# A change to a kernel

A Trainium2 kernel in Tile. Each change is traced through the code before it is run; then its result is given, and at the end why.

## The inputs

From the reference program:

~~~python
D_MODEL = 1024
BATCH = 1
SEQ = 512
DEPTH = 2
GRID_W = 64
CTX_LEN = 256
ROPE_DIM = 64
ROPE_BASE = 10000.0
EPS = 1e-6
HG_HEADS = 4
HG_DIM = 128
HG_W = HG_HEADS * HG_DIM
MLA_HEADS = 4
MLA_NOPE = 128
MLA_ROPE = ROPE_DIM
MLA_V = 128
MLA_Q_RANK = 384
MLA_KV_RANK = 256
DA_HEADS = 4
DA_DIM = ROPE_DIM
DA_V = 2 * DA_DIM
RT_HEADS = 4
RT_K = ROPE_DIM
RT_V = 128
MLP_HIDDEN = 4 * D_MODEL
CHUNK = 64
Q_BLOCK = 128
ADA_STD = 0.5
N_EVEN = (DEPTH + 1) // 2
N_ODD = DEPTH // 2
A_SPLITS = (HG_W, HG_W, HG_W, HG_W, HG_W, MLA_Q_RANK, MLA_KV_RANK, MLA_ROPE)
C_SPLITS = (DA_HEADS * 2 * DA_DIM, DA_HEADS * 2 * DA_DIM, DA_HEADS * DA_V,
            RT_HEADS * RT_K, RT_HEADS * RT_K, RT_HEADS * RT_V, RT_HEADS * RT_V)
A_IN = sum(A_SPLITS)
C_IN = sum(C_SPLITS)
MIX_W = HG_W + MLA_HEADS * MLA_V
kernel_name = "hybrid_hgrn2_mla_diffattn_retnet_dit"
~~~

The reference program's inputs, by name, type and shape:

~~~text
x: float32 [1, 512, 1024]
c: float32 [1, 1024]
ctx: float32 [1, 256, 1024]
c_ctx: float32 [1024]
ada_w: float32 [2, 1024, 6144]
ada_b: float32 [2, 6144]
norm_w: float32 [2, 2, 1024]
w_o: float32 [2, 1024, 1024]
mlp_w1: float32 [2, 1024, 4096]
mlp_w2: float32 [2, 4096, 1024]
a_w_in: float32 [1, 1024, 3264]
hg_lb: float32 [1, 2, 512]
hg_norm: float32 [1, 128]
mla_q_norm: float32 [1, 384]
mla_kv_norm: float32 [1, 256]
mla_w_uq: float32 [1, 384, 768]
mla_w_ukv: float32 [1, 256, 1024]
mla_qk_q: float32 [1, 192]
mla_qk_k: float32 [1, 192]
c_w_in: float32 [1, 1024, 3072]
da_lambda: float32 [1, 4, 64]
da_qk_q: float32 [1, 64]
da_qk_k: float32 [1, 64]
da_subln: float32 [1, 128]
rt_decay: float32 [1, 2, 4]
rt_norm: float32 [1, 128]
~~~

## The kernel

This version passes the check below. Parts that the changes do not touch are left out, as marked.

~~~python
import math
from contextlib import ExitStack
from itertools import islice
import numpy as np
import concourse.bass as bass
import concourse.tile as tile
from concourse import mybir
from concourse.masks import make_identity
from concourse._compat import with_exitstack
F32 = mybir.dt.float32
F32R = mybir.dt.float32r
I32 = mybir.dt.int32
# ... lines 13 to 16 left out
P = 128
D = 1024
KT = 8
NC = 256
NL = 512
T = NC + NL
NT = T // P
CTX, LAT = 1, 0
BOTH = (CTX, LAT)
ONLY = (LAT,)
SIZE = {CTX: NC, LAT: NL}
TILES = {CTX: (0, 1), LAT: (2, 3, 4, 5)}
# ... lines 29 to 35 stand in the diff
def chain(*gens):
    for g in gens:
        yield from g
def steps(items):
    for cost, fn in items:
        fn()
        yield cost
class Duo:
    def __init__(self, t):
        self.t = t
    def at(self, j, s):
        return self.t[s][:, j, :]
    def tok(self, j, i):
        s, k = seg_of(i)
        return self.t[s][:, j, k * P:(k + 1) * P]
class Plane:
    def __init__(self, duo, j):
        self.duo, self.j = duo, j
    def at(self, s):
        return self.duo.at(self.j, s)
    def tok(self, i):
        return self.duo.tok(self.j, i)
class Kernel:
    def __init__(self, ctx, tc, a):
        self.tc, self.nc, self.a = tc, tc.nc, a
        ec = ctx.enter_context
        self.cp = ec(tc.tile_pool(name="const", bufs=1))
        self.wp = ec(tc.tile_pool(name="weights", bufs=1))
        self.tp = ec(tc.tile_pool(name="work", bufs=1))
# ... lines 65 to 82 stand in the diff
        return self.tp.tile([P, NL], F32, tag="p", name=self.uid("p"), bufs=7)[:, :n]
    def duo(self, dt=F32, segs=BOTH):
        t = {}
        if CTX in segs:
# ... lines 87 to 93 stand in the diff
        self.clock += cost
        while self.clock >= self.pace:
            self.clock -= self.pace
            next(self.background, None)
# ... lines 98 to 109 stand in the diff
                done[i] += c
                self.tick(c)
    def braid(self, main, fill, ratio):
        gens, done, wait, seen = [iter(main), iter(fill)], [0.0, 0.0], [None, None], set()
        while gens[0] is not None or gens[1] is not None:
# ... lines 115 to 121 stand in the diff
                if c[0] == "set":
                    seen.add(c[1])
                else:
                    wait[i] = c[1]
            else:
                done[i] += c
                self.tick(c)
    def load(self, name, shape, dt=F32):
# ... lines 130 to 143 left out
        self.adab = self.load("ada_b", (P, 2, 48))
        self.normw = self.load("norm_w", (P, 2, 2, KT))
# ... lines 146 to 152 left out
        self.pv = self.load("pvec", (P, 20))
# ... lines 154 to 158 left out
    def weight(self, src, n=P):
        nc, cols = self.nc, src.shape[-1]
        per = 512 // n
        pieces = {}
        def get(part, k):
            c = k // per
# ... lines 165 to 172 stand in the diff
            return pieces[c][part][:, (k % per) * n:(k % per + 1) * n]
        return get
# ... lines 175 to 179 left out
    def linear(self, w, xs, segs, evac, cut=None):
        nk = len(xs)
        for s in segs:
# ... lines 183 to 190 left out
            yield (nk - (cut or 0)) * 3 * SIZE[s] / 2400
    def linears(self, items, xs, segs, ready):
# ... lines 193 to 199 stand in the diff
                for (w, _), o in zip(items, outs):
                    for j, (wp, xp) in enumerate(PASSES):
                        self.nc.tensor.matmul(o, lhsT=w(wp, k), rhs=xs[k].at(xp, s),
                                              start=(k == 0 and j == 0), stop=(k == nk - 1 and j == 2))
# ... lines 204 to 231 stand in the diff
    def split_scaled(self, hi, lo, src, w):
        self.nc.scalar.activation(hi, src, AF.Identity, scale=w)
        self.nc.vector.scalar_tensor_tensor(lo, src, w, hi.bitcast(F32), op0=ALU.mult, op1=ALU.subtract)
    def rsqrt(self, m, cols):
# ... lines 236 to 239 left out
        for _ in range(3):
            nc.vector.tensor_mul(t, y, y)
            nc.vector.scalar_tensor_tensor(t, t, -0.5, m, op0=ALU.mult, op1=ALU.mult)
            nc.vector.scalar_tensor_tensor(y, t, 1.5, y, op0=ALU.add, op1=ALU.mult)
# ... lines 244 to 250 stand in the diff
            x = planes[s].rearrange("p (t g i) -> p g t i", g=4, i=32)
            for g in range(4):
# ... lines 253 to 259 stand in the diff
    def rstd(self, st, n, eps=EPS, epscol=None):
        m = self.small(tuple(st.shape[1:]))
        if epscol is None:
            self.nc.vector.tensor_scalar(m, st, 1.0 / n, eps, op0=ALU.mult, op1=ALU.add)
        else:
            self.nc.vector.scalar_tensor_tensor(m, st, 1.0 / n, epscol, op0=ALU.mult, op1=ALU.add)
# ... lines 266 to 278 stand in the diff
        for s in segs:
            acc[s] = self.tmp(SIZE[s])
# ... lines 281 to 288 left out
    def norm_apply(self, h, x, A, sh, s, bc, ks=range(KT)):
        nc = self.nc
        for k in ks:
            t = self.tmp(SIZE[s])
            hi, lo = h[k].at(0, s), h[k].at(1, s)
# ... lines 294 to 307 stand in the diff
        return h, gen()
    def last_linear(self, w, xs, segs, ev, x):
        bc = {}
        gen = self.linear(w, xs, segs, ev, 3)
        for s in segs:
            self.tick(next(gen))
            if s == LAT and CTX in segs:
# ... lines 315 to 324 stand in the diff
        s = self.small((2, KT))
        nc.scalar.activation(s, self.cmod, AF.Sigmoid)
        self.cc = self.cp.tile([P, KT, 32], F32, tag="cc", name="cc")
        nc.vector.memset(self.cc, 0.0)
        for r in range(2):
# ... lines 330 to 364 stand in the diff
        nc.vector.tensor_sub(d, self.lbr, self.lbr)
# ... lines 366 to 382 left out
    def gated_out(self, o, G, s, out):
        nc = self.nc
        f = TILES[s][0]
        sq, t = self.tmp(SIZE[s]), self.tmp(SIZE[s])
# ... lines 387 to 398 stand in the diff
        return o[:, :n]
    def hg_proj(self, hd, h, st):
        nc = self.nc
        a = self.a["w_in0"]
        FF, KK = st["FF"], st["KK"] = self.duo(), self.duo()
# ... lines 404 to 412 left out
        QQ, AG = st["QQ"], st["AG"] = self.duo(), self.duo()
# ... lines 414 to 424 left out
    def hg_levels(self, st):
        nc, view = self.nc, self.view
        FF, KK, QQ, AG = (st[x] for x in ("FF", "KK", "QQ", "AG"))
        U = {CTX: self.cx(), LAT: self.lat()}
        dec = {s: self.small(2 * SIZE[s] // P, tag=f"dec{s}", bufs=2) for s in BOTH}
        cur = {s: (FF.t[s], 0, SIZE[s], 0) for s in BOTH}
        for lv in range(7):
            b = 1 << lv
            for s in BOTH:
                n = SIZE[s]
# ... lines 435 to 441 stand in the diff
                nb = n // (2 * b)
# ... lines 443 to 450 left out
                A = AG.at(0, s)
                nc.vector.copy_predicated(A.rearrange("p (a b) -> p a b", a=nch),
# ... lines 453 to 463 stand in the diff
            yield SIZE[s] / P * 0.22
    def hg_tail(self, hd, st, v, out):
        nc = self.nc
        QQ, AG, KX, dec = (st[x] for x in ("QQ", "AG", "KX", "dec"))
        vh = lambda c: v(c)[:, hd * P:(hd + 1) * P]
        S = {}
        S8, S2 = self.lat(shape=(P, 8, P)), self.tmp(NC)
        room = [S8[:, i, :] for i in range(8)] + [S2[:, i * P:(i + 1) * P] for i in range(2)]
        prev = [None, None]
        for c2 in zip((0, 1, 2, 3, 4, 5), (1, 0, 5, 4, 3, 2)):
            for d, c in enumerate(c2):
                if prev[d] is not None:
# ... lines 476 to 482 stand in the diff
                    nc.vector.tensor_copy(new, o[:, :P])
                else:
                    s, j = seg_of(c)
                    i = d * (SIZE[s] // P) + j
                    nc.vector.scalar_tensor_tensor(new, prev[d], dec[s][:, i:i + 1], o[:, :P], op0=ALU.mult, op1=ALU.add)
# ... lines 488 to 494 stand in the diff
                    if (d, c) in S:
                        mm.append((S[d, c], QQ.tok(1 - d, c)))
# ... lines 497 to 504 stand in the diff
        nc.vector.stream_shuffle(a, x, SHUF)
# ... lines 506 to 508 left out
    def softmax2(self, jobs, segs, sc):
# ... lines 510 to 521 stand in the diff
                if s == LAT:
                    nc.vector.reduce_max(mx[:, nb - 1, j:j + 1], tiles[j][s], axis=AX.X)
            if s == CTX:
                nc.vector.reduce_max(mx[:, 0, :], oc.rearrange("p (j n) -> p j n", j=2), axis=AX.X)
        neg = self.small(2)
# ... lines 527 to 540 left out
        if nb > 1:
            tot = self.small(2)
# ... lines 543 to 558 stand in the diff
        return pt
    def pv_mm(self, o, v, pt):
        nk = len(pt)
        for k in range(nk):
            for j, (x, z) in enumerate(PASSES):
                self.nc.tensor.matmul(o, lhsT=v(x, k), rhs=pt[k][z], start=(k == 0 and j == 0),
# ... lines 565 to 571 stand in the diff
    def mla_pre(self, h, st):
# ... lines 573 to 589 left out
        sq = {s: self.tmp(SIZE[s]) for s in BOTH}
# ... lines 591 to 595 left out
        nc.vector.tensor_scalar(self.ekr, self.stats(sq, BOTH, rows=64), 1.0 / 192, EPS,
                                op0=ALU.mult, op1=ALU.add)
        self.rope(kr[LAT])
        ckv = st["ckv"] = [self.duo(F32R) for _ in range(2)]
# ... lines 600 to 616 left out
    def mla_prep(self, hd, st):
        nc, a = self.nc, self.a
        cq, ckv, kr = st["cq"], st["ckv"], st["kr"]
        scale = (128 + 64) ** -0.5
# ... lines 621 to 628 stand in the diff
                nc.scalar.activation(qr[s], z, AF.Identity, scale=self.pv[:, 7:8])
                nc.scalar.activation(sq[s], z, AF.Square)
# ... lines 631 to 639 left out
        qrp, krp, eq = st["rope", pr]
        b0, b1 = 64 * hh, 64 * hh + 64
        qn, kp = self.duo(F32R), self.duo(F32R)
        kw, sk = [{s: self.tmp(SIZE[s]) for s in BOTH} for _ in range(2)]
# ... lines 644 to 663 left out
        sc = self.small(NT, tag="sc", bufs=3)
        nc.vector.tensor_scalar(sc, rq, scale, None, op0=ALU.mult)
        yield 2.0
        st["qk", hd] = (qn, kp, qrp, krp, sc, self.small(NT, tag="rs", bufs=3))
    def mla_scores(self, hd, qi, ksegs, st, job):
        qn, kp, qrp, krp, sc, rs = st["qk", hd]
        b0, b1 = 64 * (hd % 2), 64 * (hd % 2) + 64
        terms = []
        for i, j in PASSES:
            terms.append((lambda q, i=i: qn.tok(i, q), lambda s, j=j: kp.at(j, s)))
            terms.append((lambda q, i=i: qrp.tok(i, q)[b0:b1], lambda s, j=j: krp.at(j, s)[b0:b1]))
        job["p"], tot = self.softmax2([(terms, qi), (terms, qi + 1)], ksegs, sc[:, qi:qi + 2])
        self.nc.vector.reciprocal(rs[:, qi:qi + 2], tot)
# ... lines 677 to 688 stand in the diff
        nc.scalar.copy(bc, b[:, :NC])
        s, k = seg_of(qi)
        nc.vector.tensor_mul(y[4 + hd].at(s)[:, k * P:(k + 2) * P], o, bc)
    def mla_jobs(self, hd, st, y):
        jobs = []
        for qi, ksegs, c in ((2, BOTH, 1.0), (4, BOTH, 1.0), (0, (CTX,), 0.33)):
            job = {}
            jobs.append(((3.9 * c, lambda qi=qi, ksegs=ksegs, job=job: self.mla_scores(hd, qi, ksegs, st, job)),
                         (3.3 * c, lambda qi=qi, ksegs=ksegs, job=job: self.mla_values(hd, qi, ksegs, st, job, y))))
        return jobs
    def da_lambda(self):
# ... lines 700 to 710 left out
        nc.vector.tensor_scalar(self.nlam, d, -LAM_INIT, None, op0=ALU.add)
        self.subw = self.sp.tile([P, 1], F32, tag="subw", name="subw")
# ... lines 713 to 721 stand in the diff
            nc.scalar.activation(sq, z, AF.Square)
        yield from self.linear(self.weight(a["w_in1"][hd]), h, ONLY, ev)
# ... lines 724 to 735 stand in the diff
            nc.scalar.activation(sk[s], z, AF.Square)
        yield from self.linear(self.weight(a["w_in1"][4 + hd]), h, BOTH, ev)
# ... lines 738 to 740 left out
        for s in BOTH:
            f, n = TILES[s][0], len(TILES[s])
            rx = self.tmp(SIZE[s])
            nc.vector.tensor_copy(rx.rearrange("p (n c d) -> p n c d", c=2, d=64),
                                  rk[:, 2 * f:2 * (f + n)].rearrange("p (n c) -> p n c", c=2).unsqueeze(3)
# ... lines 746 to 761 stand in the diff
        nc.vector.reciprocal(r, tot[:, 1:2])
        nc.vector.scalar_tensor_tensor(w1, r, self.nlam, tot[:, 0:1], op0=ALU.mult, op1=ALU.mult)
        nc.vector.scalar_tensor_tensor(ecol[:, i:i + 1], tot[:, 0:1], EPS, tot[:, 0:1], op0=ALU.mult, op1=ALU.mult)
        for s in BOTH:
            nc.vector.scalar_tensor_tensor(p0[s], p1[s], w1, p0[s], op0=ALU.mult, op1=ALU.add)
# ... lines 767 to 778 stand in the diff
        if qi == 4:
            r = self.rstd(self.stats({LAT: sq}, ONLY), P, epscol=st["ecol", hd])
            nc.vector.tensor_mul(y[hd].at(LAT), t, self.rows(r, LAT, 2))
    def da_jobs(self, hd, st, y):
        job = {}
        st["ecol", hd] = self.small(4, tag="ecol", bufs=2)
        sc = [(2.0, lambda qi=qi: self.da_scores(hd, qi, st, job)) for qi in TILES[LAT]]
        va = [(3.3, lambda qi=qi: self.da_values(hd, qi, st, job, y)) for qi in (2, 4)]
# ... lines 787 to 814 left out
        qp, kp = st["qk", pr] = self.duo(F32R, ONLY), self.duo(F32R)
# ... lines 816 to 839 left out
    def rt_scores(self, hd, st):
        nc = self.nc
        E, C = st["E", hd]
        qp, kp = st["qk", hd // 2]
# ... lines 844 to 850 stand in the diff
            t = self.ptile()
            nc.vector.tensor_mul(t, o, w[:, :NL])
            hi, lo = self.cx(F32R, (P, NL)), self.cx(F32R, (P, NL))
            self.split(hi, lo, t)
            pt.append((hi, lo))
            yield 0.65
# ... lines 857 to 871 stand in the diff
            t = self.duo(F32R, segs)
# ... lines 873 to 885 left out
    def mlp(self, l, h, x, segs, first, ready, last=False):
        nc = self.nc
        for b in range(4):
# ... lines 889 to 903 left out
            for m in range(KT):
# ... lines 905 to 908 left out
                if b == 3 and m == KT - 1 and not last:
                    return self.last_linear(w, hid, segs, ev, x)
# ... lines 911 to 922 stand in the diff
        for k in range(n):
            if k % 2 == 0:
                t = self.duo(segs=segs)
            y.append(Plane(t, k % 2))
# ... lines 927 to 955 stand in the diff
        self.weave(self.hg_levels(hg[0]), chain(self.hg_gate(0, h, hg[0]), self.hg_proj(1, h, hg[1])), 1.5)
        for hd in range(1, 4):
            nxt = self.hg_proj(hd + 1, h, hg[hd + 1]) if hd < 3 else iter(())
            self.weave(chain(self.hg_tail(hd - 1, hg[hd - 1], v, y[hd - 1]), self.hg_levels(hg[hd])),
                  chain(self.hg_gate(hd, h, hg[hd]), nxt), 1.5)
        st = {}
# ... lines 962 to 977 stand in the diff
        h, ready = self.norm(x, self.A[0][1], self.mod[0][:, 24:32, :], bc)
        bc = self.mlp(0, h, x, BOTH, first, ready)
# ... lines 980 to 994 stand in the diff
        self.rt_decay()
        rs = {}
        def attend():
            late = []
            for hd in range(4):
                yield ("wait", ("prep", hd))
                sc, va = self.da_jobs(hd, st, y)
                yield from steps(sc[:1] + late + sc[1:3] + va[:1] + sc[3:])
                yield ("set", ("head", hd))
                late = va[1:]
            yield from steps(late)
        def prepare():
            yield ("set", ("prep", 0))
            for hd in range(1, 4):
                if hd > 1:
                    yield ("wait", ("head", hd - 2))
                yield from self.da_prep(hd, h, st)
                yield ("set", ("prep", hd))
                yield from self.rt_gate(hd - 1, h, rs)
            yield ("wait", ("head", 2))
# ... lines 1015 to 1021 stand in the diff
        self.rt_table(0, rs)
        gen, rs["rv"] = self.v_tiles(self.rows_weight(a["w_rv"]), h)
        self.run(gen)
        del h, st
        y += self.pairs(ONLY, 4)
# ... lines 1027 to 1033 stand in the diff
        self.mlp(1, h, x, ONLY, first, ready, True)
        for k in range(KT):
# ... lines 1036 to 1048 left out
    rows = NL // 64
    row = np.repeat(np.arange(rows, dtype=np.float32), 64)
# ... lines 1051 to 1062 left out
def _layout(i):
    i = {k: np.asarray(v) for k, v in i.items()}
    f = {}
# ... lines 1066 to 1073 stand in the diff
    kr = w[:, 3200:3264]
# ... lines 1075 to 1091 left out
    pv = np.zeros((P, 20), np.float32)
# ... lines 1093 to 1118 left out
~~~

## The check

Each version is built for the chip and then run in the instruction-level simulator with its race detector on. The run must end, and the outputs must be finite and agree with the reference within bounds. A version can fail by a data race, a semaphore race, a deadlock, NaN or inf, wrong values, a read of memory that it has not written, or a refusal by the build. The simulator fills memory that was never written with NaN and refuses most reads of bytes that still belong to an earlier tile. Tile gives a tile its slot at its first write; tiles of one tag take their slots in the order in which the code first writes them, while other ready work may be reordered; a deadlock over slots is found when the kernel is built.

## Change 1, to the kernel above

~~~diff
--- before.py
+++ after.py
@@ -29,7 +29,8 @@
 EPS = 1e-6
 LAM_INIT = 0.8 - 0.6 * math.exp(-0.3)
 SHUF = [(i + 16) % 32 for i in range(32)]
-RATIO = 1.6
+RATIO0, RATIO1 = 1.2, 1.8
+BANKS = {"mm": 2, "sc": 2, "tr": 1, "st": 1, "pv": 1, "ad": 1}
 PASSES = ((0, 0), (0, 1), (1, 0))
 def seg_of(i):
     return (CTX, i) if i < 2 else (LAT, i - 2)
@@ -65,18 +66,24 @@
         self.sp = ec(tc.tile_pool(name="small", bufs=1))
         self.pp = ec(tc.tile_pool(name="psum", bufs=1, space=bass.MemoryType.PSUM))
         self.dp = ec(tc.tile_pool(name="dram", bufs=1, space=bass.MemoryType.DRAM))
-        self.n = 0
+        self.n, self.side = 0, 1
         self.clock, self.pace, self.background = 0.0, 4.0, iter(())
     def uid(self, s):
         self.n += 1
         return f"{s}_{self.n}"
     def ps(self, tag="mm"):
-        return self.pp.tile([P, 512], F32, tag=tag, name=self.uid(tag), bufs={"mm": 3, "aux": 5}[tag])
+        return self.pp.tile([P, 512], F32, tag=tag, name=self.uid(tag), bufs=BANKS[tag])
+    def side_ps(self):
+        return self.ps("tr" if self.side == 0 else "st")
     def lat(self, dt=F32, shape=(P, 2, NL)):
-        return self.tp.tile(list(shape), dt, tag="lat", name=self.uid("lat"), bufs=22)
+        return self.tp.tile(list(shape), dt, tag="lat", name=self.uid("lat"), bufs=20)
     def cx(self, dt=F32, shape=(P, 2, NC)):
         return self.tp.tile(list(shape), dt, tag="ctx", name=self.uid("ctx"), bufs=20)
+    def pieces(self, dt=F32):
+        return self.wp.tile([P, 2, 512], dt, tag="ast", name=self.uid("ast"), bufs=3)
     def tmp(self, n=NL, dt=F32):
+        if self.side == 0:
+            return self.ptile(n)
         tag, bufs = ("tmp", 4) if n > NC else ("tmpc", 4)
         return self.tp.tile([P, n], dt, tag=tag, name=self.uid(tag), bufs=bufs)
     def ptile(self, n=NL):
@@ -87,7 +94,8 @@
             t[CTX] = self.cx(dt)
         t[LAT] = self.lat(dt)
         return Duo(t)
-    def small(self, cols, tag="sm", bufs=28, dt=F32):
+    def small(self, cols, tag=None, bufs=24, dt=F32):
+        tag = tag or f"sm{self.side}"
         shape = [P, cols] if isinstance(cols, int) else [P] + list(cols)
         return self.sp.tile(shape, dt, tag=tag, name=self.uid(tag), bufs=bufs)
     def tick(self, cost):
@@ -98,12 +106,17 @@
     def run(self, gen):
         for c in gen:
             self.tick(c)
+    def step(self, gen, side):
+        self.side = side
+        c = next(gen, None)
+        self.side = 1
+        return c
     def weave(self, main, fill, ratio):
         done = [0.0, 0.0]
         gens = [iter(main), iter(fill)]
         while gens[0] is not None or gens[1] is not None:
             i = 0 if gens[1] is None or (gens[0] is not None and done[0] * ratio <= done[1]) else 1
-            c = next(gens[i], None)
+            c = self.step(gens[i], i)
             if c is None:
                 gens[i] = None
             else:
@@ -115,7 +128,7 @@
             free = [gens[i] is not None and (wait[i] is None or wait[i] in seen) for i in range(2)]
             assert any(free)
             i = 0 if free[0] and (not free[1] or done[0] * ratio <= done[1]) else 1
-            c = next(gens[i], None)
+            c = self.step(gens[i], i)
             if c is None:
                 gens[i] = None
             elif isinstance(c, tuple):
@@ -165,8 +178,8 @@
             if c not in pieces:
                 w = min(512, cols - c * 512)
                 st = self.stage(src[:, c * 512:c * 512 + w])
-                hi = self.wp.tile([P, 512], F32R, tag="whi", name=self.uid("whi"), bufs=4)
-                lo = self.wp.tile([P, 512], F32R, tag="wlo", name=self.uid("wlo"), bufs=4)
+                hi = self.wp.tile([P, 512], F32R, tag="whi", name=self.uid("whi"), bufs=6)
+                lo = self.wp.tile([P, 512], F32R, tag="wlo", name=self.uid("wlo"), bufs=6)
                 nc.scalar.copy(hi[:, :w], st)
                 (nc.gpsimd if n == P else nc.vector).tensor_sub(lo[:, :w], st, hi[:, :w].bitcast(F32))
                 pieces[c] = (hi, lo)
@@ -193,7 +206,7 @@
         nk = len(xs)
         for s in segs:
             next(ready)
-            outs = [self.ps("mm" if s == LAT else "aux")[:, :SIZE[s]] for _ in items]
+            outs = [self.ps("mm" if s == LAT else "sc")[:, :SIZE[s]] for _ in items]
             for k in range(nk):
                 if k == 4 and s != segs[-1]:
                     next(ready)
@@ -204,28 +217,43 @@
             for (_, evac), o in zip(items, outs):
                 evac(s, o)
             yield len(items) * nk * 3 * SIZE[s] / 2400
-    def token_major(self, w, xs, n, tiles, evac, ready=None, lead=0):
+    def token_major(self, w, xs, n, evac, ready=None, lead=0):
         nk = len(xs)
-        outs = [self.ps("mm" if j < 2 else "aux")[:, :n] for j in range(len(tiles))]
+        outs = {}
         if ready is not None:
             next(ready)
         for k in range(nk + lead):
             if ready is not None and k in (lead - 1, lead):
                 next(ready)
             cost = 0.0
-            for i, o in zip(tiles, outs):
+            for i, tag in zip(range(NT), ("sc", "sc", "tr", "pv", "ad", "mm")):
                 kk = k if i < 2 else k - lead
                 if not 0 <= kk < nk:
                     continue
+                if kk == 0:
+                    outs[i] = self.ps(tag)[:, :n]
                 for j, (wp, xp) in enumerate(PASSES):
-                    self.nc.tensor.matmul(o, lhsT=xs[kk].tok(xp, i), rhs=w(wp, kk),
+                    self.nc.tensor.matmul(outs[i], lhsT=xs[kk].tok(xp, i), rhs=w(wp, kk),
                                           start=(kk == 0 and j == 0), stop=(kk == nk - 1 and j == 2))
                 cost += 3 * n / 2400
             if k < nk + lead - 1:
                 yield cost
-        for i, o in zip(tiles, outs):
-            evac(i, o)
+        for i in range(NT):
+            evac(i, outs[i])
         yield cost
+    def token_pairs(self, w, xs, evac):
+        nk = len(xs)
+        for p in range(NT // 2):
+            o = self.ps()
+            for c in range(2):
+                for k in range(nk):
+                    for j, (wp, xp) in enumerate(PASSES):
+                        self.nc.tensor.matmul(o[:, c * NC:(c + 1) * NC], lhsT=xs[k].tok(xp, 2 * p + c), rhs=w(wp, k),
+                                              start=(k == 0 and j == 0), stop=(k == nk - 1 and j == 2))
+                if c == 0:
+                    yield nk * 3 * NC / 2400
+            evac(p, o)
+            yield nk * 3 * NC / 2400
     def split(self, hi, lo, src):
         self.nc.scalar.copy(hi, src)
         self.nc.vector.tensor_sub(lo, src, hi.bitcast(F32))
@@ -244,7 +272,7 @@
         return y
     def stats(self, planes, segs, ones=None, rows=P):
         ones = self.ones if ones is None else ones
-        o = self.ps(tag="aux")
+        o = self.side_ps()
         c = 0
         for s in segs:
             n = SIZE[s] // P
@@ -253,7 +281,7 @@
                 self.nc.tensor.matmul(o[32 * g:32 * g + 32, c:c + 32 * n], lhsT=ones[:rows], rhs=x[:rows, g],
                                       start=True, stop=True, tile_position=(0, 32 * g))
             c += 32 * n
-        t = self.small(192, tag="tr", bufs=2)[:, :c]
+        t = self.small(192, tag=f"tr{self.side}", bufs=2)[:, :c]
         self.nc.vector.transpose(t, o[:, :c])
         t = t.rearrange("p (t c i) -> p t c i", i=16, c=2)
         return t[:, :, :, 0] if ones is self.half else t[:, :, 0, 0]
@@ -266,13 +294,13 @@
         if len(m.shape) > 2:
             m = m.rearrange("p a b -> p (a b)")
         return self.rsqrt(m, m.shape[1])
-    def spread(self, cols, s):
-        o = self.ps(tag="aux")
+    def spread(self, cols, s, tag=None):
+        o = self.ps(tag) if tag else self.side_ps()
         for k in range(len(TILES[s])):
             self.nc.tensor.transpose(o[:, k * P:(k + 1) * P], cols(k), self.ident)
         return o[:, :SIZE[s]]
-    def rows(self, r, s, first=0):
-        return self.spread(lambda k: r[:, TILES[s][k] - first:TILES[s][k] - first + 1].to_broadcast([P, P]), s)
+    def rows(self, r, s, first=0, tag=None):
+        return self.spread(lambda k: r[:, TILES[s][k] - first:TILES[s][k] - first + 1].to_broadcast([P, P]), s, tag)
     def norm_sums(self, x, segs):
         nc = self.nc
         acc = {}
@@ -294,14 +322,14 @@
             nc.vector.scalar_tensor_tensor(t, x[k].at(s), A[:, k, s:s + 1], bc, op0=ALU.mult, op1=ALU.mult)
             nc.scalar.activation(hi, t, AF.Identity, bias=sh[:, k, s:s + 1])
             nc.vector.scalar_tensor_tensor(lo, t, sh[:, k, s:s + 1], hi.bitcast(F32), op0=ALU.add, op1=ALU.subtract)
-    def norm(self, x, A, sh, bc):
+    def norm(self, x, A, sh, bc, *tag):
         segs = tuple(s for s in BOTH if s in bc)
         h = [self.duo(F32R, segs) for _ in range(KT)]
         def gen():
             self.norm_apply(h, x, A, sh, segs[0], bc[segs[0]]())
             yield
             if len(segs) > 1:
-                o = bc[segs[1]]()
+                o = bc[segs[1]](*tag)
                 yield
                 self.norm_apply(h, x, A, sh, segs[1], o)
                 yield
@@ -315,10 +343,10 @@
                 r, f = self.norm_sums(x, (CTX,))
             self.tick(next(gen))
         if CTX in segs:
-            o = self.rows(r, CTX, f)
+            o = self.rows(r, CTX, f, "st")
             bc[CTX] = lambda: o
         rl, fl = self.norm_sums(x, ONLY)
-        bc[LAT] = lambda: self.rows(rl, LAT, fl)
+        bc[LAT] = lambda tag="tr": self.rows(rl, LAT, fl, tag)
         return bc
     def ada_setup(self):
         nc = self.nc
@@ -330,35 +358,48 @@
             nc.vector.tensor_mul(self.cc[:, :, r], self.cmod[:, r, :], s[:, r, :])
         self.mod = [self.cp.tile([P, 48, 2], F32, tag=f"mod{l}", name=f"mod{l}") for l in range(2)]
         self.A = [[self.cp.tile([P, KT, 2], F32, tag=f"A{l}{n}", name=f"A{l}{n}") for n in range(2)] for l in range(2)]
-    def ada(self, l, rnd, wide=False, chunks=range(4)):
-        nc = self.nc
-        for c in chunks:
-            o = self.ps()
-            for k in range(KT):
-                if wide:
-                    if k % 2 == 0:
-                        w2 = self.lat()
-                        nc.sync.dma_start(w2, self.a["ada_w"][l, rnd, c, k:k + 2].rearrange("c p n -> p c n"))
-                    st = w2[:, k % 2, :]
-                else:
-                    st = self.wp.tile([P, 512], F32, tag="ast", name=self.uid("ast"), bufs=6)
-                    nc.sync.dma_start(st, self.a["ada_w"][l, rnd, c, k])
-                for g in range(4):
-                    nc.tensor.matmul(o[32 * g:32 * g + 32, :P], lhsT=self.cc[:, k, :],
-                                     rhs=st[:, g * P:(g + 1) * P], start=(k == 0), stop=(k == KT - 1),
-                                     tile_position=(0, 32 * g))
-                if k % 2:
-                    yield 0.7
-            tr = self.small(192, tag="tr", bufs=2)[:, :P]
-            nc.vector.transpose(tr, o[:, :P])
-            t0 = rnd * 16 + c * 4
-            nc.vector.tensor_tensor(self.mod[l][:, t0:t0 + 4, :], tr.rearrange("p (t r) -> p t r", r=32)[:, :, 0:2],
-                                    self.adab[:, l, t0:t0 + 4].unsqueeze(2).to_broadcast([P, 4, 2]), op=ALU.add)
-            if t0 // 8 in (1, 4):
-                n, k = t0 // 32, t0 % 8
-                nc.vector.scalar_tensor_tensor(self.A[l][n][:, k:k + 4, :], self.mod[l][:, t0:t0 + 4, :], 1.0,
-                                               self.normw[:, l, n, k:k + 4].unsqueeze(2).to_broadcast([P, 4, 2]),
-                                               op0=ALU.add, op1=ALU.mult)
+    def ada_out(self, l, t0, n, o):
+        nc = self.nc
+        tr = self.tmp()[:, :32 * n]
+        nc.vector.transpose(tr, o)
+        mod = self.mod[l][:, t0:t0 + n, :]
+        nc.vector.tensor_tensor(mod, tr.rearrange("p (t r) -> p t r", r=32)[:, :, 0:2],
+                                self.adab[:, l, t0:t0 + n].unsqueeze(2).to_broadcast([P, n, 2]), op=ALU.add)
+        for m, first in enumerate((8, 32)):
+            a, b = max(t0, first), min(t0 + n, first + 8)
+            if a < b:
+                nc.vector.scalar_tensor_tensor(self.A[l][m][:, a - first:b - first, :], mod[:, a - t0:b - t0, :], 1.0,
+                                               self.normw[:, l, m, a - first:b - first].unsqueeze(2)
+                                               .to_broadcast([P, b - a, 2]), op0=ALU.add, op1=ALU.mult)
+    def ada_load(self, c):
+        tiles = []
+        for i in range(4):
+            w = self.pieces() if c == 3 and i else self.lat()
+            self.nc.sync.dma_start(w.rearrange("p a b -> p (a b)"), self.a["ada_w0"][c, i])
+            tiles.append(w.rearrange("p a (g n) -> p a g n", g=4))
+        return tiles
+    def ada_first(self, c, tiles):
+        o = self.ps()[:, :P]
+        for k in range(KT):
+            for g in range(4):
+                self.nc.tensor.matmul(o[32 * g:32 * g + 32, :], lhsT=self.cc[:, k, :], rhs=tiles[k // 2][:, k % 2, g, :],
+                                      start=(k == 0), stop=(k == KT - 1), tile_position=(0, 32 * g))
+            if k % 2:
+                yield 0.6
+        self.ada_out(0, 4 * c, 4, o)
+    def ada(self, rnd):
+        nc = self.nc
+        o = self.ps("ad")
+        for k in range(KT):
+            for j in range(2):
+                w = self.pieces()
+                nc.sync.dma_start(w.rearrange("p a b -> p (a b)"), self.a["ada_w"][rnd - 1, k, j])
+                for g in range(2):
+                    c = 64 * j + 32 * g
+                    nc.tensor.matmul(o[c:c + 32, :], lhsT=self.cc[:, k, :], rhs=w[:, g, :], start=(k == 0),
+                                     stop=(k == KT - 1), tile_position=(0, c))
+                yield 0.5
+        self.ada_out(rnd // 3, rnd % 3 * 16, 16, o)
     def hg_bounds(self):
         nc = self.nc
         d, s = self.small(8), self.small(8)
@@ -387,12 +428,13 @@
         nc.scalar.activation(sq, o, AF.Square)
         nc.vector.tensor_mul(t, o, G)
         r = self.rstd(self.stats({s: sq}, (s,)), P)
+        yield 2.5
         nc.vector.tensor_mul(out, t, self.rows(r, s, f))
     @staticmethod
     def view(t, off, dims):
         return bass.AP(t.tensor, t[:].offset + off, [list(t[:].ap[0])] + [list(x) for x in dims])
     def level(self, kx, qx, n):
-        o = self.ps(tag="aux")
+        o = self.ps("sc" if self.side == 0 else "st")
         for c in range(n // P):
             self.nc.tensor.matmul(o[:, c * P:(c + 1) * P], lhsT=kx[:, c * P:(c + 1) * P],
                                   rhs=qx[:, c * P:(c + 1) * P], start=True, stop=True)
@@ -435,7 +477,7 @@
                 nch = n // P
                 Q, K = QQ.t[s], KK.t[s]
                 Tt, toff, tn, uoff = cur[s]
-                kx, qx = (self.ptile(n), self.ptile(n)) if s == LAT else (self.tmp(n), self.tmp(n))
+                kx, qx = self.tmp(n), self.tmp(n)
                 halves = ((2 * b, n // (2 * b)), (n + b, 2), (1, b))
                 nc.scalar.copy(qx.rearrange("p (a b c) -> p a b c", b=2, c=b), view(Q, 0, halves))
                 nc.scalar.copy(kx.rearrange("p (a b c) -> p a b c", b=2, c=b), view(K, 0, halves))
@@ -453,11 +495,11 @@
                                           self.masks[:, lv, :].unsqueeze(1).to_broadcast([P, nch, P]),
                                           self.level(kx, qx, n).rearrange("p (a b) -> p a b", a=nch))
                 yield nch * 0.22
-        KX = st["KX"] = self.duo()
+        KX = st["KX"] = Duo(U)
         st["dec"] = dec
         for s in BOTH:
             for d in range(2):
-                o = self.ps(tag="aux")
+                o = self.ps("tr")
                 for c in range(SIZE[s] // P):
                     nc.tensor.transpose(o[:, c * P:(c + 1) * P], KK.t[s][:, d, c * P:(c + 1) * P], self.ident)
                 nc.scalar.copy(KX.at(d, s), o[:, :SIZE[s]])
@@ -476,7 +518,7 @@
                     S[d, c] = prev[d]
                 if c == (5, 2)[d]:
                     continue
-                o = self.ps(tag="aux")
+                o = self.ps("tr")
                 nc.tensor.matmul(o[:, :P], lhsT=KX.tok(d, c), rhs=vh(c), start=True, stop=True)
                 new = room.pop(0)
                 if prev[d] is None:
@@ -488,7 +530,7 @@
                 prev[d] = new
             yield 0.44
         for s in BOTH:
-            o = self.ps()
+            o = self.ps("pv")
             for j, c in enumerate(TILES[s]):
                 mm = [(vh(c), AG.at(0, s)[:, j * P:(j + 1) * P])]
                 for d in range(2):
@@ -497,8 +539,8 @@
                 for n, (l, r) in enumerate(mm):
                     nc.tensor.matmul(o[:, j * P:(j + 1) * P], lhsT=l, rhs=r, start=(n == 0), stop=(n == len(mm) - 1))
             yield SIZE[s] / P * 0.66
-            self.gated_out(o[:, :SIZE[s]], AG.at(1, s), s, out.at(s))
-            yield 0.8
+            yield from self.gated_out(o[:, :SIZE[s]], AG.at(1, s), s, out.at(s))
+            yield 0.4
     def rope(self, x):
         nc = self.nc
         a, b = self.tmp(), self.tmp()
@@ -510,12 +552,12 @@
         nc = self.nc
         nb = len(segs)
         mx, sm = self.small((nb, 2)), self.small((nb, 2))
-        oc = self.ps(tag="aux")
+        oc = self.ps("ad")
         tiles = [{CTX: oc[:, j * NC:(j + 1) * NC]} for j in range(2)]
         for s in segs:
             for j, (terms, qi) in enumerate(jobs):
                 if s == LAT:
-                    tiles[j][s] = self.ps(tag="aux")
+                    tiles[j][s] = self.ps("sc")
                 n = len(terms)
                 for i, (l, r) in enumerate(terms):
                     nc.tensor.matmul(tiles[j][s], lhsT=l(qi), rhs=r(s), start=(i == 0), stop=(i == n - 1))
@@ -543,16 +585,17 @@
             nc.vector.tensor_add(tot, sm[:, 0, :], sm[:, 1, :])
             return p, tot
         return p, sm[:, 0, :]
-    def transpose_probs(self, p, segs, room):
+    def transpose_probs(self, p, segs):
         pt = []
         for s in segs:
             for g in range(0, len(TILES[s]), 2):
-                o = self.ps(tag="aux")
+                o = self.ps("tr")
                 for k in range(2):
                     for j in range(2):
                         self.nc.tensor.transpose(o[:, (2 * k + j) * P:(2 * k + j + 1) * P],
                                                  p[j][s][:, (g + k) * P:(g + k + 1) * P], self.ident)
-                hi, lo = room()
+                t = self.pieces(F32R)
+                hi, lo = t[:, 0, :], t[:, 1, :]
                 self.split(hi, lo, o)
                 for k in range(2):
                     pt.append((hi[:, k * NC:(k + 1) * NC], lo[:, k * NC:(k + 1) * NC]))
@@ -565,7 +608,7 @@
                                       stop=(k == nk - 1 and j == 2))
     def v_tiles(self, w, xs, *ready):
         g = [self.lat(F32R) for _ in range(NT)]
-        gen = self.token_major(w, xs, 512, range(NT), lambda i, o: self.split(g[i][:, 0, :], g[i][:, 1, :], o), *ready)
+        gen = self.token_major(w, xs, 512, lambda i, o: self.split(g[i][:, 0, :], g[i][:, 1, :], o), *ready)
         return gen, lambda hd: (lambda part, i: g[i][:, part, hd * P:(hd + 1) * P])
     def rows_weight(self, src):
         return self.weight(src, 512)
@@ -621,8 +664,8 @@
         pr, hh = hd // 2, hd % 2
         if hh == 0:
             vv = st["v", pr] = [self.lat(F32R, (P, 2, 2, 256)) for _ in range(3)]
-            yield from self.token_major(self.weight(a["w_uv"][pr], 256), ckv, 256, range(NT),
-                                        lambda i, o: self.split(vv[i // 2][:, 0, i % 2, :], vv[i // 2][:, 1, i % 2, :], o))
+            yield from self.token_pairs(self.weight(a["w_uv"][pr], 256), ckv, lambda j, o: self.split(
+                vv[j][:, 0].rearrange("p a b -> p (a b)"), vv[j][:, 1].rearrange("p a b -> p (a b)"), o))
             qrp, krp = self.duo(F32R), self.duo(F32R)
             qr, sq = [{s: self.tmp(SIZE[s]) for s in BOTH} for _ in range(2)]
             def ev(s, z):
@@ -677,12 +720,9 @@
     def mla_values(self, hd, qi, ksegs, st, job, y):
         nc = self.nc
         rs, hh, vv = st["qk", hd][5], hd % 2, st["v", hd // 2]
-        o = self.ps()[:, :NC]
-        def room():
-            t = self.lat(F32R)
-            return t[:, 0, :], t[:, 1, :]
-        self.pv_mm(o, lambda part, i: vv[i // 2][:, part, i % 2, hh * P:(hh + 1) * P], self.transpose_probs(job["p"], ksegs, room))
-        b = self.ps(tag="aux")
+        o = self.ps("pv")[:, :NC]
+        self.pv_mm(o, lambda part, i: vv[i // 2][:, part, i % 2, hh * P:(hh + 1) * P], self.transpose_probs(job["p"], ksegs))
+        b = self.ps("tr")
         for k in range(2):
             nc.tensor.transpose(b[:, k * P:(k + 1) * P], rs[:, qi + k:qi + k + 1].to_broadcast([P, P]), self.ident)
         bc = self.tmp(NC)
@@ -713,9 +753,8 @@
         nc.vector.tensor_scalar(self.subw, self.pv[:, 12:13], 1.0 - LAM_INIT, None, op0=ALU.mult)
     def da_prep(self, hd, h, st):
         nc, a = self.nc, self.a
-        qz = [self.lat(F32R) for _ in range(2)]
-        for c in range(2):
-            nc.gpsimd.memset(qz[c][64 - 64 * c:128 - 64 * c].bitcast(F32), 0.0)
+        rows = [slice(0, 64), slice(64, 128)]
+        qs, ks, kl = self.lat(F32R), self.duo(F32R), {LAT: self.cx(F32R, (P, NL)), CTX: self.tmp(NC, F32R)}
         qw, sq = self.cx(shape=(P, NL)), self.cx(shape=(P, NL))
         def ev(s, z):
             nc.scalar.activation(qw, z, AF.Identity, scale=self.pv[:, 10:11])
@@ -724,12 +763,10 @@
         rq = self.rstd(self.stats({LAT: sq}, ONLY, self.half), 64)
         yield 1.4
         self.rope(qw)
-        for c in range(2):
-            b = slice(64 * c, 64 * c + 64)
-            self.split(qz[c][b, 0, :], qz[c][b, 1, :], qw[b])
+        for c, b in enumerate(rows):
+            self.split(qs[b, c, :], qs[rows[1 - c], c, :], qw[b])
         sc = self.small(8, tag="sc", bufs=3)
         nc.vector.tensor_scalar(sc, rq, 64 ** -0.5, None, op0=ALU.mult)
-        kp = self.duo(F32R)
         kw, sk = [{LAT: self.cx(shape=(P, NL)), CTX: self.tmp(NC)} for _ in range(2)]
         def ev(s, z):
             nc.scalar.activation(kw[s], z, AF.Identity, scale=self.pv[:, 11:12])
@@ -746,16 +783,21 @@
                                   .to_broadcast([P, n, 2, 64]))
             bc = self.spread(lambda k: rx[:, k * P:(k + 1) * P], s)
             nc.vector.tensor_mul(kw[s], kw[s], bc)
-            self.split(kp.at(0, s), kp.at(1, s), kw[s])
+            for c, b in enumerate(rows):
+                hi = ks.at(c, s)
+                self.split(hi[b], kl[s][b], kw[s][b])
+                nc.gpsimd.tensor_copy(hi[rows[1 - c]], hi[b])
             yield 0.4
-        st["qk", hd] = (qz, kp, sc)
+        st["qk", hd] = (qs, ks, kl, sc)
     def da_scores(self, hd, qi, st, job):
         nc = self.nc
-        qz, kp, sc = st["qk", hd]
+        qs, ks, kl, sc = st["qk", hd]
         jobs = []
         for c in range(2):
-            jobs.append(([(lambda q, x=x, c=c: qz[c][:, x, (q - 2) * P:(q - 1) * P],
-                           lambda s, z=z: kp.at(z, s)) for x, z in PASSES], qi))
+            b = slice(64 * c, 64 * c + 64)
+            tile = lambda q: slice((q - 2) * P, (q - 1) * P)
+            jobs.append(([(lambda q, c=c: qs[:, c, tile(q)], lambda s, c=c: ks.at(c, s)),
+                          (lambda q, c=c, b=b: qs[b, c, tile(q)], lambda s, b=b: kl[s][b])], qi))
         i = qi - 2
         (p0, p1), tot = self.softmax2(jobs, BOTH, sc[:, 2 * i:2 * i + 2])
         r, w1, ecol = self.small(1), self.small(1), st["ecol", hd]
@@ -767,12 +809,11 @@
         job[qi] = p0
     def da_values(self, hd, qi, st, job, y):
         nc = self.nc
-        o = self.ps()[:, :NC]
-        room = lambda: (self.wp.tile([P, NL], F32R, tag="ast", name=self.uid("ast"), bufs=6), self.cx(F32R, (P, NL)))
-        self.pv_mm(o, st["v"](hd), self.transpose_probs([job[qi], job[qi + 1]], BOTH, room))
+        o = self.ps("pv")[:, :NC]
+        self.pv_mm(o, st["v"](hd), self.transpose_probs([job[qi], job[qi + 1]], BOTH))
         c = slice((qi - 2) * P, qi * P)
         if qi == 2:
-            st["sq"], st["t"] = self.cx(shape=(P, NL)), self.cx(shape=(P, NL))
+            st["sq"], st["t"] = self.ptile(), self.ptile()
         sq, t = st["sq"], st["t"]
         nc.scalar.activation(sq[:, c], o, AF.Square)
         nc.scalar.activation(t[:, c], o, AF.Identity, scale=self.subw)
@@ -844,7 +885,7 @@
         b = slice(64 * (hd % 2), 64 * (hd % 2) + 64)
         pt = st["pt", hd] = []
         for i in range(NT):
-            o = self.ps(tag="aux")
+            o = self.ps(("sc", "sc", "ad")[i % 3])
             for j, (x, z) in enumerate(PASSES):
                 nc.tensor.matmul(o, lhsT=kp.tok(x, i)[b], rhs=qp.at(z, LAT)[b], start=(j == 0), stop=(j == 2))
             w = C[:, 128 - 128 * i:] if i < 2 else E[:, 384 - 128 * (i - 2):]
@@ -857,15 +898,15 @@
         if hd < 3:
             self.rt_table(hd + 1, st)
     def rt_values(self, hd, st, y):
-        o = self.ps()
+        o = self.ps("pv")
         pt, v = st["pt", hd], st["rv"](hd)
         for k in range(NT):
             for j, (x, z) in enumerate(PASSES):
                 self.nc.tensor.matmul(o, lhsT=v(x, k), rhs=pt[k][z], start=(k == 0 and j == 0),
                                       stop=(k == NT - 1 and j == 2))
             yield 0.65
-        self.gated_out(o, st["G", hd], LAT, y[4 + hd].at(LAT))
-        yield 1.8
+        yield from self.gated_out(o, st["G", hd], LAT, y[4 + hd].at(LAT))
+        yield 0.4
     def proj(self, l, y, x, segs):
         ys = []
         for k in range(KT):
@@ -911,12 +952,11 @@
                 self.run(self.linear(w, hid, segs, ev))
     def load_x(self, src, segs=BOTH):
         x = []
-        for k in range(KT):
-            if k % 2 == 0:
-                t = self.duo(segs=segs)
-            x.append(Plane(t, k % 2))
+        for k in range(0, KT, 2):
+            t = self.duo(segs=segs)
+            x += [Plane(t, 0), Plane(t, 1)]
             for s in segs:
-                self.nc.sync.dma_start(x[k].at(s), src(k, s))
+                self.nc.sync.dma_start(t.t[s], src[s][k:k + 2].rearrange("c p n -> p c n"))
         return x
     def pairs(self, segs, n=KT):
         y = []
@@ -927,29 +967,42 @@
         return y
     def main(self, out):
         nc, a = self.nc, self.a
-        x_in = lambda k, s: a["x"][k] if s == LAT else a["ctx"][k]
+        x_in = {LAT: a["x"], CTX: a["ctx"]}
         self.constants()
         x = self.load_x(x_in)
         self.ada_setup()
+        loads = {c: self.ada_load(c) for c in (0, 2)}
+        w = self.rows_weight(a["w_hv"])
+        for k in range(3):
+            w(0, k)
         r, f = self.norm_sums(x, BOTH)
         bc = {s: self.tmp(SIZE[s]) for s in BOTH}
         for s in BOTH:
             nc.scalar.copy(bc[s], self.rows(r, s, f))
-        self.run(self.ada(0, 0, True, (0, 2)))
         h = [self.duo(F32R) for _ in range(KT)]
-        vt = [self.lat() for _ in range(3)]
+        vt = {}
+        def v_out(i, o):
+            if i % 2 == 0:
+                vt[i // 2] = self.lat()
+            nc.scalar.copy(vt[i // 2][:, i % 2, :], o)
         v = lambda i: vt[i // 2][:, i % 2, :]
-        values = self.token_major(self.rows_weight(a["w_hv"]), h, 512, range(NT), lambda i, o: nc.scalar.copy(v(i), o))
+        values = self.token_major(w, h, 512, v_out)
+        mm = lambda c: self.ada_first(c, loads.pop(c))
+        apply = lambda s, ks: self.norm_apply(h, x, self.A[0][0], self.mod[0][:, 0:8, :], s, bc[s], ks)
+        self.run(chain(mm(0), mm(2)))
+        for c in (1, 3):
+            loads[c] = self.ada_load(c)
         for s in BOTH:
-            self.norm_apply(h, x, self.A[0][0], self.mod[0][:, 0:8, :], s, bc[s], range(4))
-        self.weave(islice(values, 4), self.ada(0, 0, True, (1, 3)), 1.0)
+            apply(s, range(4))
+        self.run(islice(values, 2))
+        self.weave(islice(values, 2), chain(mm(1), mm(3)), 2.0)
         for s in BOTH:
-            self.norm_apply(h, x, self.A[0][0], self.mod[0][:, 0:8, :], s, bc[s], range(4, 8))
+            apply(s, range(4, 8))
+        self.run(values)
         del x, bc
         self.constants2()
         self.hg_bounds()
-        self.run(values)
-        self.background = chain(*[self.ada(l, r) for l, r in ((0, 1), (0, 2), (1, 0), (1, 1), (1, 2))])
+        self.background = chain(*[self.ada(r) for r in range(1, 6)])
         y = self.pairs(BOTH, 4)
         hg = [{} for _ in range(4)]
         self.run(self.hg_proj(0, h, hg[0]))
@@ -962,16 +1015,27 @@
         self.weave(self.hg_tail(3, hg[3], v, y[3]), self.mla_pre(h, st), 4.0)
         del h, hg, vt
         y += self.pairs(BOTH, 4)
+        self.run(self.background)
         self.run(self.mla_prep(0, st))
-        late = []
-        for hd in range(4):
-            main = list(late)
-            for sc, va in self.mla_jobs(hd, st, y):
-                main = main[:-1] + [sc] + main[-1:] + [va] if main else [sc, va]
-            late = main[-1:]
-            self.weave(steps(main[:-1]), self.mla_prep(hd + 1, st) if hd < 3 else iter(()), 1.0)
-        self.run(steps(late))
-        self.run(self.background)
+        def attend():
+            late = []
+            for hd in range(4):
+                yield ("wait", ("prep", hd))
+                main = list(late)
+                for sc, va in self.mla_jobs(hd, st, y):
+                    main = main[:-1] + [sc] + main[-1:] + [va] if main else [sc, va]
+                late = main[-1:]
+                yield from steps(main[:-1])
+                yield ("set", ("head", hd))
+            yield from steps(late)
+        def prepare():
+            yield ("set", ("prep", 0))
+            for hd in range(1, 4):
+                if hd > 1:
+                    yield ("wait", ("head", hd - 2))
+                yield from self.mla_prep(hd, st)
+                yield ("set", ("prep", hd))
+        self.braid(attend(), prepare(), RATIO0)
         x = self.load_x(x_in)
         bc = self.proj(0, y, x, BOTH)
         first = self.mlp_first(0)
@@ -980,15 +1044,15 @@
         w = self.rows_weight(a["w_dv"])
         for k in range(4):
             w(0, k)
-        h, ready = self.norm(x, self.A[1][0], self.mod[1][:, 0:8, :], bc)
+        h, ready = self.norm(x, self.A[1][0], self.mod[1][:, 0:8, :], bc, "mm")
         y = self.pairs(ONLY, 4)
         st = {}
         gen, st["v"] = self.v_tiles(w, h, ready, 3)
         for c in islice(gen, 4):
             pass
-        xd = [self.dp.tile([P, NL], F32, tag=f"xd{k}", name=f"xd{k}") for k in range(KT)]
-        for k in range(KT):
-            nc.sync.dma_start(xd[k], x[k].at(LAT))
+        xd = self.dp.tile([KT, P, NL], F32, tag="xd", name="xd")
+        for k in range(0, KT, 2):
+            nc.sync.dma_start(xd[k:k + 2].rearrange("c p n -> p c n"), x[k].duo.t[LAT])
         del x
         self.weave(gen, self.da_prep(0, h, st), 1.0)
         self.da_lambda()
@@ -1015,7 +1079,7 @@
             yield from self.rt_gate(3, h, rs)
             for pr in range(2):
                 yield from self.rt_qk(pr, h, rs)
-        self.braid(attend(), prepare(), RATIO)
+        self.braid(attend(), prepare(), RATIO1)
         rs["rel"] = [self.lat(shape=(P, 896)) for _ in range(3)]
         for i, t in enumerate(rs["rel"]):
             nc.sync.dma_start(t, a["reltab"][i])
@@ -1027,7 +1091,7 @@
         self.run(self.rt_scores(0, rs))
         for hd in range(4):
             self.weave(self.rt_scores(hd + 1, rs) if hd < 3 else iter(()), self.rt_values(hd, rs, y), 1.4)
-        x = self.load_x(lambda k, s: xd[k], ONLY)
+        x = self.load_x({LAT: xd}, ONLY)
         bc = self.proj(1, y, x, ONLY)
         first = self.mlp_first(1)
         h, ready = self.norm(x, self.A[1][1], self.mod[1][:, 24:32, :], bc)
@@ -1066,8 +1130,11 @@
     f["x"] = np.ascontiguousarray(i["x"][0].T).reshape(KT, P, NL)
     f["ctx"] = np.ascontiguousarray(i["ctx"][0].T).reshape(KT, P, NC)
     f["cmod"] = np.ascontiguousarray(np.stack([i["c"][0], i["c_ctx"]]).reshape(2, KT, P).transpose(2, 0, 1))
-    aw = i["ada_w"].reshape(2, KT, P, 3, 4, 4, 4, 32)
-    f["ada_w"] = np.ascontiguousarray(aw.transpose(0, 3, 4, 1, 2, 6, 5, 7)).reshape(2, 3, 4, KT, P, 512)
+    aw = i["ada_w"].reshape(2, KT, P, 3, 16, 4, 32).transpose(0, 3, 1, 2, 5, 4, 6).reshape(6, KT, P, 4, 16, 32)
+    f["ada_w0"] = np.ascontiguousarray(
+        aw[0].reshape(4, 2, P, 4, 4, 4, 32).transpose(4, 0, 2, 1, 3, 5, 6)).reshape(4, 4, P, 1024)
+    f["ada_w"] = np.ascontiguousarray(
+        aw[1:].reshape(5, KT, P, 2, 2, 16, 32).transpose(0, 1, 3, 2, 4, 5, 6)).reshape(5, KT, 2, P, 1024)
     f["ada_b"] = np.ascontiguousarray(i["ada_b"].reshape(2, 48, P).transpose(2, 0, 1))
     f["norm_w"] = np.ascontiguousarray(i["norm_w"].reshape(2, 2, KT, P).transpose(3, 0, 1, 2))
     w = i["a_w_in"][0]
~~~

### Trace

1. Hunks in order.
 - `RATIO` becomes `RATIO0, RATIO1`. PSUM tags mm 3 and aux 5 become mm 2, sc 2, tr/st/pv/ad 1 each: 8 banks.
 - `side` picks tr or st, `sm0`/`sm1`, `tr0`/`tr1`, and `ptile` instead of `tmp`. `lat` goes from 22 to 20, whi/wlo from 4 to 6, ast from 6×2 KiB to 3×4 KiB.
 - `weave`/`braid` step through `step`. `token_major` creates banks lazily; `token_pairs` is new.
 - stats, spread, rows and norm get new tags.
 - `ada` is regrouped into `ada_load`, `ada_first` and `ada`, with new host layouts.
 - `gated_out` becomes a generator. `KX` reuses `U`. Softmax, transposes and values get new tags.
 - `da_prep`/`da_scores` use packed `qs, ks, kl`. `sq, t` move to `p`.
 - `load_x` and `xd` batch DMAs. `main` is reordered and MLA attention is braided.

2. Ada layout. The host index is d = rnd·2048 + t·128 + q·32 + i. `transpose(0, 3, 1, 2, 5, 4, 6)` gives (l, rnd, k, p, q, t, i). For `ada`, q = 2j+g lands at `c = 64 * j + 32 * g`, with 512 columns (t, i). The 32×32 transpose puts o[32q+r, 32t+i] at tr[32q+i, 32t+r], and `r=32)[:, :, 0:2]` keeps the two conditions: output t·128+32q+i. For round 0, `transpose(4, 0, 2, 1, 3, 5, 6)` gives (c, pair, p, k%2, q, t, i), matching `tiles[k // 2][:, k % 2, g, :]`. Chunk 2: t0=8, a=8, b=12, filling A[0:4]. Round 2: t0=32, A[1] from 32 to 40. Round 5: l=1, t0=32. All agree. Quadrants are disjoint, so each `start` clears only its own bits, as the Trainium skill's PSUM page states for trn2.

3. Start of `main`. Are lat slots sufficient? x takes 4 and loads 0 and 2 take 8. Loads 1 and 3 add 4+1 (three pieces go to ast, exactly 3 slots), making 17. `h` is first written after `mm(0), mm(2)` have read theirs, so 8 slots return: 4+5+8 = 17. `vt` is created lazily at evacuation, adding 3, at most 20 in total. `values` holds sc 2, tr, pv, ad and one mm; `ada_first` takes the other mm. `islice` twice by 2 plus `run(values)` covers k 0..7, and planes 4..7 of h are written before the fifth step.

4. Background. Each step runs `tick` after `step` has restored side 1, so `ada_out` takes `tmp`, not `p`. Its bank ad is held over many yields. Does anyone else need ad? Only `softmax2`, `rt_scores` and `token_major` do; the first `token_major` ends before the background is set, and `self.run(self.background)` now precedes MLA. Closed.

5. `last_linear`: `o = self.rows(r, CTX, f, "st")` occupies the only st bank, then `norm_sums(x, ONLY)` requests st again, while the readers of `o` come later in `norm_apply` for CTX. Is this a cycle? Those readers need tmpc slots, x, A and h's ctx tiles; none depends on `rl`. x holds 4 ctx and hid 8, leaving 8 for h. The LAT statistic simply waits; other ready work may go ahead. No cycle. In `v_tiles`, `bc[LAT]("mm")` takes one mm and token 5 the other.

6. HGRN. Side 0 puts kx, qx and `S2` in `p`, level in sc, state matmuls in tr, outputs in pv; side 1 uses mm and st. `KX = st["KX"] = Duo(U)`: U is read as a level scratch, then overwritten by `nc.scalar.copy(KX.at(d, s)...)`; Tile's access tracking orders that write after the reads, and `dec` is a separate tile. Lat at `hg_tail(0)` with `hg_proj(2)`: h 8, vt 3, KX/QQ/AG 3, S8 1, head 1's four = 19. If proj(2)'s four are queued before y, they take one free slot, then KX, S8 and QQ, released before the LAT `gated_out` ends; y takes AG after `tensor_mul(t, o, G)`. No cycle.

7. MLA braid. `token_pairs` writes [P,512] per pair and splits into `vv[j][:, 0]` flattened: token 2p+c at columns c·256. Correct. Each half finishes before the next `start`, so cleared bits do no harm. prep(2) with head 1 may exceed 20 lat slots; the remainder is released by head 1's scores (qn, kp, qrp, krp), and attention itself allocates no new lat there. The transposed probabilities use ast, three groups in three slots.

8. DA scores. For c=0: qs[0:64,0] = q_hi, qs[64:128,0] = q_lo; ks.at(0): rows 0:64 k_hi, copied to 64:128. The first term gives q_hi·k_hi + q_lo·k_hi, the second q_hi·k_lo from `kl[s][b]`. For c=1 the halves swap. This equals the three PASSES, and every row read is written. The subtract has both inputs on one quadrant and shifts only its output by 64 partitions; `gpsimd.tensor_copy` likewise shifts an SBUF tile. The Trainium skill does not say such a shift is refused.

9. DA slots. tmpc: first-write order is kw, sk, rx, kl; with the previous kl live, sk is dead before the new kl, so 4 suffice. lat: h 8 + v 6 + y 2 + two heads × 2 = 20, exactly full. After head 2 the set precedes its late values, so `rt_qk` may queue before y's second pair is first written: 8+6+1+2+qp0,kp0,qp1 = 20 still admits y if only two are queued. By costs, attention is about 40.5·1.8 = 73 against about 66; the gate and part of pair 0 come first, and pair 1 is unlikely before the late step. Not a demonstrated cycle.

10. p tag, 7 slots, with `sq, t` added. Scores at qi 5 hold p0(4), sq and t. If CTX of both jobs shares one tile, a score needs 3: 2+2+3 = 7. If it takes 4, the sum is 8 and va(4) depends on that score, a cycle. The allocation lines are left out. Without the new planes, three scores before the first value give 2+2+3 = 7, which fits the shared reading; `oc` also holds both jobs side by side.

11. Other places. RT: scores use sc and ad, values pv and st. `xd` is [KT,P,NL], sliced in pairs on both write and read, tracked by tile. `linears` on mm 2 holds at most two items at a time; the item list is left out. SBUF: lat −8 KiB, weights +8, ast equal, smalls grow slightly; the total cannot be formed.

12. No printed line shows a certain fault. The riskiest new access is `sq, t` in `p` (step 10), closed by the 2+2+3 = 7 count only if the CTX tile is shared. A slot deadlock is the leading residual possibility, then space at the build. The forecast is a pass.

Verdict before the run: it passes the check (chance of passing: 70 in 100).

### Result

The version failed with a data race.

~~~text
PsumBankConflict: PSUM bank conflict (core 0): PE WRITE(ad_2166_11548) and the earlier PE WRITE(ad_2166_11548) both use PSUM bank 7, partitions 0-31, and nothing orders them: the earlier instruction is PE instruction #6537 and engine PE is only synchronized with PE instructions through #6523. PSUM collision: two Tensor Engine matmuls from different row tiles (stationary operands at SBUF partitions 0 and 64, tiling mode 64x128) write the same PSUM bank quadrant (partitions 0-127 and 0-127) without ordering. The PE array runs different row tiles of one tiling mode concurrently; on trn2 this is NRT error 1004 (PSUM_COLLISION) at 4 or more fp32 columns per matmul and silently wrong sums at 1-2 columns.
Prior Instruction I-11550 :  PE Matmult out=[dt.float32@ad_2166_11548_set:[[512, 128], [1, 256]]] in=[dt.float32r@tmpc_2101_11164_set:[[256, 64], [1, 256]], dt.float32r@lat_2097_11160_set:[[1024, 64], [1, 128]]] start_tensor_calc=False stop_tensor_calc=True tile_size=(64, 128) tile_position=(0, 0) 
Current Instruction I-11552 :  PE Matmult out=[dt.float32@ad_2166_11548_set+256:[[512, 128], [1, 256]]] in=[dt.float32r@tmpc_2101_11164_set+16384:[[256, 64], [1, 256]], dt.float32r@lat_2097_11160_set+66048:[[1024, 64], [1, 128]]] start_tensor_calc=False stop_tensor_calc=True tile_size=(64, 128) tile_position=(64, 0)  update:S[PE_49]+=13
Current Instruction Traceback
~~~

## Trying a fix

I-11550 and I-11552 are the second terms of `da_scores` for c=0 and c=1 on CTX, reading `kl[s][b]` from the tmpc tile at partitions 0 and 64. Both write the one bank `oc`, tag ad: columns 0:256, then 256:512. PE instruction #6537 is the earlier write, and PE is synchronized only through #6523. Tile adds nothing beyond queue order between two TensorE writes into one tile; the full-height first term of c=1 supplies no wait. The new `b` term set this off: all old operands spanned 128 partitions. One repair is to finish the first job before the second enters `oc`. The joint `reduce_max` comes too late; one per job gives that wait while keeping packing and bank count. LAT jobs have separate sc banks; MLA and retention scores keep one row half per bank.

~~~diff
--- before.py
+++ after.py
@@ -562,8 +562,5 @@
                 for i, (l, r) in enumerate(terms):
                     nc.tensor.matmul(tiles[j][s], lhsT=l(qi), rhs=r(s), start=(i == 0), stop=(i == n - 1))
-                if s == LAT:
-                    nc.vector.reduce_max(mx[:, nb - 1, j:j + 1], tiles[j][s], axis=AX.X)
-            if s == CTX:
-                nc.vector.reduce_max(mx[:, 0, :], oc.rearrange("p (j n) -> p j n", j=2), axis=AX.X)
+                nc.vector.reduce_max(mx[:, segs.index(s), j:j + 1], tiles[j][s], axis=AX.X)
         neg = self.small(2)
         if nb > 1:
~~~

VectorE's maximum of job 0 waits for its last matmul, and Tile's bank tracking makes job 1's first write to `oc` wait for that read, although the columns differ. The maxima land in the same places: CTX at index 0, LAT at `nb - 1`. No tile or slot is added. The build had already succeeded, so slots and space mattered less; a changed schedule, or a fault in later differential attention, retention or the last MLP, could still show. A pass is likely. Chance of passing: 82 in 100.

The patched version passed the check.

The pass bears out the row-tile cause. The patch cures the fault: the second job's CTX matmuls now follow VectorE's read of the first job's. It orders more than needed, since `mla_scores` shares `softmax2` and its two jobs use one row half. Given up is the second job's freedom to issue its CTX matmuls straight behind the first job's: they now wait for a VectorE read, and CTX takes two `reduce_max` instructions in place of one. The packed operands stay. The patched version was not run on a chip.

## Why change 1 failed

The Trainium skill's PSUM page gives the rule: different row tiles must not write one PSUM bank at the same time, and software has to keep them apart. Disjoint columns do not help. Before the change, `qz` was zero-padded, so both operands of every `da_scores` matmul spanned 128 rows and no row tiles arose there.

The same page measured error 1004 on trn2 for such writes from 4 fp32 columns per matmul; here there are 256. Whether the 128-row matmul issued between the two would keep them apart on a chip was not run.

The trace in hindsight. Step 8 went wrong. It worked out "the second q_hi·k_lo from `kl[s][b]`" and checked the algebra, the written rows and the operand shifts, but never asked which row tile each matmul uses, which bank it writes, or what orders those writes.

Step 10 noted that "`oc` also holds both jobs side by side" and used that only for slot counting. Joined to step 8, it puts both row halves into one `ad` bank. Step 2's disjoint quadrants are column tiles and say nothing of row tiles.

Step 10's suspected `p` cycle did not occur: the failing version had already been built when its race was reported, and the patched version leaves `sq, t` in `self.ptile()` and passes. Step 12's claim that no printed line shows a certain fault is false, because the lines of `softmax2` and `da_scores` that make this one are printed. Its ranking of `sq, t` as the riskiest new access and its forecast of a pass were wrong as well.

To carry over. When a change turns full-height matmuls into ones of 64 or 32 rows, list for each the starting partition of its operands and the PSUM bank and quadrant it writes. Writes from two different row tiles of one tiling mode into one bank and quadrant need an ordering other than issue order, even when their columns are disjoint.
